# A change to a kernel

A Trainium2 kernel in Tile. Each change is traced through the code before it is run; then its result is given, and at the end why.

## The inputs

From the reference program:

~~~python
D_MODEL = 1024
BATCH = 1
SEQ = 1024
DEPTH = 1
HEAD_DIM = 64
RET_HEADS = 8
ATTN_HEADS = 8
ATTN_KV_HEADS = 2
ATTN_GROUP = ATTN_HEADS // ATTN_KV_HEADS
RET_WIDTH = RET_HEADS * HEAD_DIM
ATTN_WIDTH = ATTN_HEADS * HEAD_DIM
KV_WIDTH = ATTN_KV_HEADS * HEAD_DIM
MIX_WIDTH = RET_WIDTH + ATTN_WIDTH
IN_PROJ_WIDTH = 4 * RET_WIDTH + ATTN_WIDTH + 2 * KV_WIDTH
CHUNK = 128
WINDOW = 128
BLOCK = 128
PLE_DIM = 256
FFN_HIDDEN = ((8 * D_MODEL + 767) // 768) * 256
ALPHA = (2.0 * DEPTH) ** 0.25
BETA = (8.0 * DEPTH) ** -0.25
LN_EPS = 1e-5
GN_EPS = 1e-5
NEG_INF = -1e30
kernel_name = "hybrid_retention_swa_deepnorm_encoder"
_drawn_inputs = setup_inputs
def setup_inputs(seed: int = 0) -> dict:
    key = jax.random.key(seed)
    ks = jax.random.split(key, 18)
    nrm = lambda k, shape, scale: jax.random.normal(k, shape, jnp.float32) * scale
    base_log2 = -5.0 - jnp.arange(RET_HEADS, dtype=jnp.float32)
    return {
        "x": nrm(ks[0], (BATCH, SEQ, D_MODEL), 1.0),
        "p": nrm(ks[1], (DEPTH, BATCH, SEQ, PLE_DIM), 1.0),
        "w_in": nrm(ks[2], (DEPTH, D_MODEL, IN_PROJ_WIDTH), D_MODEL ** -0.5),
        "ret_decay_fwd": base_log2[None] + nrm(ks[3], (DEPTH, RET_HEADS), 0.1),
        "ret_decay_bwd": base_log2[None] + nrm(ks[4], (DEPTH, RET_HEADS), 0.1),
        "ret_gn_gain": 1.0 + nrm(ks[5], (DEPTH, RET_WIDTH), 0.02),
        "attn_sink": nrm(ks[6], (DEPTH, ATTN_HEADS), 0.5),
        "w_out": nrm(ks[7], (DEPTH, MIX_WIDTH, D_MODEL), BETA * MIX_WIDTH ** -0.5),
        "ln1_gain": 1.0 + nrm(ks[8], (DEPTH, D_MODEL), 0.02),
        "ln1_bias": nrm(ks[9], (DEPTH, D_MODEL), 0.02),
        "w_ffn_gate": nrm(ks[10], (DEPTH, D_MODEL, FFN_HIDDEN), D_MODEL ** -0.5),
        "w_ffn_up": nrm(ks[11], (DEPTH, D_MODEL, FFN_HIDDEN), D_MODEL ** -0.5),
        "w_ffn_down": nrm(ks[12], (DEPTH, FFN_HIDDEN, D_MODEL), BETA * FFN_HIDDEN ** -0.5),
        "w_ple_proj": nrm(ks[13], (DEPTH, PLE_DIM, D_MODEL), BETA * PLE_DIM ** -0.5),
        "w_ple_gate": nrm(ks[14], (DEPTH, D_MODEL, D_MODEL), D_MODEL ** -0.5),
        "ln2_gain": 1.0 + nrm(ks[15], (DEPTH, D_MODEL), 0.02),
        "ln2_bias": nrm(ks[16], (DEPTH, D_MODEL), 0.02),
    }
def setup_inputs(seed=0):
    import zlib
    import numpy as np
    out = dict(_drawn_inputs(seed))
    spreads = {}
    factors = {'ret_gn_gain': 8.0,
     'attn_sink': 8.0,
     'ln1_gain': 2.96,
     'ln1_bias': 2.809,
     'ln2_gain': 2.864,
     'ln2_bias': 2.858}
    for name, (base, spread) in spreads.items():
        noise = np.random.default_rng([zlib.crc32(name.encode()), seed]).standard_normal(out[name].shape)
        drawn = base * np.exp(spread * noise) if base else spread * noise
        out[name] = __import__('jax').numpy.asarray(drawn.astype(out[name].dtype))
    for name, factor in factors.items():
        out[name] = (out[name] * factor).astype(out[name].dtype)
    return out
~~~

## The kernel

This version passes the check below. Parts that the changes do not touch are left out, as marked.

~~~python
import concourse.bass as bass
import concourse.tile as tile
from concourse import mybir
F32 = mybir.dt.float32
F32R = mybir.dt.float32r
AF = mybir.ActivationFunctionType
ALU = mybir.AluOpType
AX = mybir.AxisListType
PSUM = bass.MemoryType.PSUM
P = 128
S = 1024
D = 1024
KT = D // P
NT = S // P
HF = 512
# ... lines 16 to 19 left out
EPS = 1e-5
NKT = 3 * P
WARM = 8
NSC = 4
# ... lines 24 to 26 left out
CH = 64
NONE = 72
NCH = S // CH
C_ID, C_QD, C_B64, C_BASE = 0, 128, 192, 256
C_KF, C_KB, C_MH, C_TWO = 640, 641, 642, 643
C_W = 644
C_MF, C_MB, C_BD = 644, 708, 772
def layer(tc, xT, xn, w_first, w_mt, w_rv, w_out, w_pg, w_pe, pT, w_gu, w_dn,
          consts, dec_b, dec_c, sink, gng, lnp, out):
    nc = tc.nc
    act, dve, pool, pe, sp = nc.scalar, nc.vector, nc.gpsimd, nc.tensor, nc.sync
# ... lines 38 to 40 left out
    cp = ent(tc.tile_pool(name="cp", bufs=1))
    ps = ent(tc.tile_pool(name="ps", bufs=2, space=PSUM))
    cstack = ent(contextlib.ExitStack())
    big = cstack.enter_context(tc.tile_pool(name="big", bufs=1))
    wp = cstack.enter_context(tc.tile_pool(name="wp", bufs=4))
    uid = [0]
    def nm(s):
        uid[0] += 1
        return f"{s}{uid[0]}"
    def bank(tag, shape=(P, HF)):
        tag = ROLE[tag]
        return ps.tile(list(shape), F32, tag=tag, bufs=NB[tag], name=nm("b" + tag))
    NB = {"mm": 2, "s": 2, "t": 2, "o": 2}
    ROLE = {t: t for t in NB}
# ... lines 55 to 69 stand in the diff
        if key in last:
            tc.add_manual_dep(ins.ins, last[key], mybir.DependencyInfo(
                mybir.DependencyClass.NoSync, mybir.DependencyReason.DATA), reason="accumulation order")
        last[key] = ins.ins.name
    def rawt(w):
        return wp.tile([P, w], F32, tag="raw", bufs=2, name=nm("raw"))
    def unit(src, pl=None, tag="w", cut=1):
        r = rawt(HF)
        sp.dma_start(r, src)
        t = (pl or wp).tile([P, 2, HF], F32R, tag=tag, bufs=4, name=nm("w"))
        split(r, t[:, 0, :], t[:, 1, :])
        return t
    def unit2(src, pl=None, tag="w"):
        r = rawt(2 * HF)
        sp.dma_start(r, src)
        ts = []
        for i in range(2):
            t = (pl or wp).tile([P, 2, HF], F32R, tag=tag, bufs=4, name=nm("w"))
            split(r[:, i * HF:(i + 1) * HF], t[:, 0, :], t[:, 1, :])
            ts.append(t)
        return ts
# ... lines 91 to 93 left out
        return big.tile(list(shape), dt, tag=tag or f"A{turnA[0] % 2}", bufs=4, name=nm(name))
    def big16(shape=(P, 2, 2, S)):
        return big.tile(list(shape), F32R, tag="H", bufs=4, name=nm("H"))
    bp = cstack.enter_context(contextlib.ExitStack())
    bpool = bp.enter_context(tc.tile_pool(name="bp", bufs=1))
    def bt(shape, tag, bufs=None, dt=F32):
        return bpool.tile(list(shape), dt, tag=tag, bufs=bufs, name=nm(tag))
# ... lines 101 to 112 left out
    with tc.manual_schedule(engines={mybir.EngineType.DVE, mybir.EngineType.SP}):
        for kt in range(KT):
# ... lines 115 to 118 left out
            if kt == 0:
                w0 = rawt(2 * HF)
                sp.dma_start(w0[:, :HF], w_first[0][:, :HF])
                for h in range(2):
                    sl = slice(h * HF, (h + 1) * HF)
# ... lines 124 to 139 left out
            for h in range(2):
                sl = slice(h * HF, (h + 1) * HF)
                split(r[:, sl], xt[:, 0, sl], xt[:, 1, sl])
            xs.append(xt)
            for m, h in ([(m, h) for m in range(4) for h in range(2)] if kt else [(m, h) for h in range(2) for m in range(4)]):
                sl = slice(h * HF, (h + 1) * HF)
                mm3(st[m, h], w[:, 0, m * P:(m + 1) * P], w[:, 1, m * P:(m + 1) * P],
                    xt[:, 0, sl], xt[:, 1, sl], kt == 0, kt == KT - 1)
    cst = cp.tile([P, C_W], F32, name="cst")
# ... lines 149 to 156 left out
    skb = cp.tile([P, 8], F32, name="skb")
    sp.dma_start(skb, sink.partition_broadcast(P))
    gn = cp.tile([P, 4], F32, name="gn")
# ... lines 160 to 167 left out
    dve.tensor_scalar(u_, t_, -1.0, 1.0, ALU.mult, ALU.add)
    act.activation(rr, u_, AF.Ln)
    dve.tensor_scalar(d_, u_, 1.0, None, ALU.subtract)
    dve.tensor_scalar(m_, d_, 0.0, None, ALU.is_equal)
    dve.tensor_tensor(d_, d_, m_, ALU.subtract)
    dve.tensor_tensor(rr, rr, m_, ALU.subtract)
    dve.reciprocal(m_, d_)
    dve.tensor_tensor(rr, rr, m_, ALU.mult)
    lg = cp.tile([P, 24], F32, name="lg")
    dve.scalar_tensor_tensor(lg, rr, -1.0, t_, ALU.mult, ALU.mult)
    nskb = cp.tile([P, 8], F32, name="nskb")
    dve.tensor_scalar(nskb, skb, -1.0, None, ALU.mult)
    kd = cp.tile([P, 2, 8], F32, name="kd")
    act.activation(kd[:, 0, :], lg[:, 0:8], AF.Exp, scale=cst[:, C_KF:C_KF + 1])
    act.activation(kd[:, 1, :], lg[:, 8:16], AF.Exp, scale=cst[:, C_KB:C_KB + 1])
    lq = cp.tile([P, 8], F32, name="lq")
    for d in range(2):
        pool.tensor_copy(lq[64 * d:64 * d + 64], lg[64 * d:64 * d + 64, 8 * d:8 * d + 8])
# ... lines 186 to 191 stand in the diff
        act.activation(rk[:, h * HF:(h + 1) * HF], b, AF.Copy, scale=0.125)
# ... lines 193 to 208 stand in the diff
    pairs = [new_pair()]
    k1 = [bt([P, S], f"k1{g}", dt=F32R) for g in range(2)]
    kz = [bt([P, S], f"kz{g}", dt=F32R) for g in range(2)]
    for g in range(2):
        pool.memset(kz[g][64 * (1 - g):64 * (1 - g) + 64, :].bitcast(F32), 0.0)
    for h in range(2):
        ev_aq(st[0, h], pairs[0][2], h, 0)
    for h in range(2):
        sl = slice(h * HF, (h + 1) * HF)
        b = st[1, h]
        for g in range(2):
            a = slice(64 * g, 64 * g + 64)
            z = slice(64 * (1 - g), 64 * (1 - g) + 64)
            act.activation(k1[g][a, sl], b[a], AF.Copy)
            dve.tensor_tensor(kz[g][a, sl], b[a], k1[g][a, sl].bitcast(F32), ALU.subtract)
            act.activation(k1[g][z, sl], b[a], AF.Copy)
    for h in range(2):
        ev_rk(st[2, h], pairs[0][0], h)
# ... lines 227 to 244 stand in the diff
            b, w = hold["b"], hold["w"][kt // 4]
            c = slice((kt % 4) * P, (kt % 4 + 1) * P)
            sl = slice(h * HF, (h + 1) * HF)
            mm3(b, w[:, 0, c], w[:, 1, c], xs[kt][:, 0, sl], xs[kt][:, 1, sl], kt == 0, kt == KT - 1)
            if kt == KT - 1:
                evac(b, h)
        return [load], [lambda h=h, kt=kt: step(h, kt) for h in range(2) for kt in range(KT)]
    def enqueue(tiles):
        def both(f, g):
            f()
            g()
        for f in tiles[0][0]:
            f()
        for n, (_, steps) in enumerate(tiles):
            if n + 1 < len(tiles):
                for k, f in enumerate(tiles[n + 1][0]):
                    steps[2 * k] = lambda f=f, g=steps[2 * k]: both(f, g)
            queue.extend(steps)
    av = bt([P, NT, P], "av")
    spare = [bt([P, S], "states")]
    avt = [spare[0][:, h * HF:(h + 1) * HF] for h in range(2)]
    def ev_av(b, h):
        dve.tensor_copy(avt[h], b)
    def av_turn(h):
# ... lines 269 to 271 left out
        act.activation(av[:, 4 * h:4 * h + 4, :], tb, AF.Copy)
    rv = bt([P, NT, HF], "rv")
    def proj_rv():
        wr = []
        def load(kt):
            r = rawt(HF)
# ... lines 278 to 285 stand in the diff
                hold["b"] = bank("mm")
            b = hold["b"]
            c = slice(t * P, (t + 1) * P)
            mm3(b, xs[kt][:, 0, c], xs[kt][:, 1, c], wr[kt][:, 0, :], wr[kt][:, 1, :], kt == 0, kt == KT - 1)
            if kt == KT - 1:
                g = b.rearrange("p (g e) -> p g e", e=64)
                sm = bt([P, 8], "sm", 2)
                dve.tensor_reduce(sm, g, AX.X, ALU.add, negate=True)
                dve.scalar_tensor_tensor(rv[:, t, :].rearrange("p (g e) -> p g e", e=64),
                                         sm.unsqueeze(2).to_broadcast([P, 8, 64]), 1.0 / 64, g,
                                         ALU.mult, ALU.add)
        return [lambda kt=kt: load(kt) for kt in range(KT)], \
            [lambda t=t, kt=kt: step(t, kt) for t in range(NT) for kt in range(KT)]
    decays = {}
    def decay_q(i):
# ... lines 301 to 312 stand in the diff
        t = bt([P, 2, NCH, CH], "states")
        pool.memset(t[0:64, :, 0, :], 0.0)
        pool.memset(t[64:128, :, NCH - 1, :], 0.0)
        return t
    def rows64(k):
        return slice(64 * k, 64 * k + 64)
    class Retention:
        def __init__(self, i, y, states):
            self.i, self.y, self.states = i, y, states
            self.rk, self.dq, _ = pairs[i]
            self.kdec, self.qq = [None, None], {}
            self.qd, self.dt = decays[i]
            self.U, self.sq = [None, None], [None, None]
        def keys(self, q):
# ... lines 327 to 331 left out
            for d in range(2):
                if q == 0:
                    self.kdec[d] = bt([P, NT, P], ("qq", "pt")[d])
                for h in range(2):
                    e = rows64(h)
                    act.activation(self.kdec[d][:, 4 * q:4 * q + 4, e], tb[:, :, e], AF.Copy,
                                   scale=kd[:, d, 2 * i + h:2 * i + h + 1])
# ... lines 339 to 341 left out
        def kv(self, d):
            b = [bank("ts"[d], (P, NT, CH)) for _ in range(2)]
            ns = [[n for n in range(NT) if 2 * n + t != (NCH - 1, 0)[d]] for t in range(2)]
            for n in range(NT):
                for t in range(2):
                    for h in range(2):
                        if n in ns[t]:
                            pe.matmul(b[t][rows64(h), n, :], self.kdec[d][rows64(t), n, rows64(h)], self.value(n, t, h),
                                      start=True, stop=True)
            self.U[d] = bt([P, NCH, CH], ("qq", "pt")[d]).rearrange("p (m t) v -> p m t v", t=2)
            for t in range(2):
                n0, m = ns[t][0], len(ns[t])
                to, frm = self.U[d][:, 0:m, t ^ d], b[t][:, n0:n0 + m]
                if t:
                    dve.tensor_copy(to, frm)
                else:
                    act.activation(to, frm, AF.Copy)
        def scan(self, d, part):
# ... lines 360 to 366 stand in the diff
                n, n1 = (m - 1 - k, m - k) if d else (k, k - 1)
                add(U[:, n, 1], U[:, n1, 1], two)
# ... lines 369 to 376 stand in the diff
            for n in range(NT):
                dq = self.dq[n // 4]
                for t in range(2):
                    for h in range(2):
                        c, q = n * P + CH * t, (n % 4) * P + CH * t
                        pe.matmul(bb[h][rows64(t), n, :], self.rk[rows64(h), c:c + CH], dq[rows64(h), h, q:q + CH],
                                  start=True, stop=True)
            for h in range(2):
                dve.tensor_tensor(pt[:, h], bb[h], self.dt[:, h, :].unsqueeze(1).to_broadcast([P, NT, CH]), ALU.mult)
        def queries(self, hh):
            if hh:
                qq = [bt([P, NT, CH], ("rb", "kv1")[h]) for h in range(2)]
            else:
                qq = bt([P, 2, NT, CH], "qq")
# ... lines 391 to 397 left out
        def out(self):
            self.o = o = [bank("o", (P, NT, CH)) for _ in range(2)]
            for c in range(NCH):
                n, t = divmod(c, 2)
                for h in range(2):
                    pe.matmul(o[t][rows64(h), n, :], self.states[:, h, c, :], self.qq[c // NT][h][:, c % NT, :],
                              start=n == 0, stop=False, skip_group_check=True)
            for n in range(NT):
                for t in range(2):
                    for h in range(2):
                        pe.matmul(o[t][rows64(h), n, :], self.value(n, t, h), self.pt[rows64(t), h, n, :],
                                  start=False, stop=True, skip_group_check=True)
        def evict(self, t):
            if t == 0:
                self.squares = bt([P, 2, HF], "qq"), bt([P, 2, HF], "pt", dt=F32R)
            o, lo = self.o[t], bt([P, HF], ("rb", "kv1")[t], dt=F32R)
            of = o.rearrange("p n c -> p (n c)")
            raw, hi = (x[:, t] for x in self.squares)
# ... lines 416 to 435 stand in the diff
                for h in range(2):
# ... lines 437 to 444 stand in the diff
    class Attention:
        def __init__(self, i, y):
            self.i, self.y, self.qs = i, y, pairs[i][2]
            self.st, self.sc, self.pt, self.o = {}, {}, {}, {}
        def scores(self, n):
            i, qs = self.i, self.qs
# ... lines 451 to 453 left out
            st_ = self.st[hh]
            lo, hi = span(n)
            nk = (hi - lo) * P
            tc0 = C_BASE + (lo - n + 1) * P
            qc = slice(n * P, (n + 1) * P)
            sc = self.sc[n] = [bt([P, NKT], "sc", NSC) for _ in range(2)]
            for g in range(2):
                b = bank("s")
                pe.matmul(b[:, :nk], qs[g][:, qc], k1[g][:, lo * P:hi * P], start=True, stop=False)
# ... lines 463 to 478 stand in the diff
            rows = r[0:8, 0:P]
            act.activation(rows, b, AF.Copy)
            def store():
                sp.dma_start(home, rows)
            def fetch():
                for g in range(2):
                    sp.dma_start(r[64 * g:64 * g + 64].rearrange("p (j q) -> p j q", j=4),
                                 home.rearrange("(j g) q -> g j q", g=2)[g].partition_broadcast(64))
            later.extend((ticks[0] + at, f) for at, f in zip(LAGA[1:], (store, fetch)))
        def turn(self, n):
            lo, hi = span(n)
            self.pt[n] = []
            for g in range(2):
                tb = bank("t", (P, 4, P))
                for kb in range(hi - lo):
                    pe.transpose(tb[:, kb, :], self.sc[n][g][:, kb * P:(kb + 1) * P], ident)
# ... lines 495 to 497 left out
                p_ = bt([P, 3, P], "ptr", 4)
# ... lines 499 to 502 left out
        def values(self, n):
            hh, j = divmod(n, 4)
            lo, hi = span(n)
            if j == 0:
                self.o[hh] = bank("o", (P, 4, P))
            for kb in range(hi - lo):
                for g in range(2):
                    pe.matmul(self.o[hh][64 * g:64 * g + 64, j, :], av[:, lo + kb, 64 * g:64 * g + 64],
                              self.pt[n][g][:, kb, :], start=kb == 0, stop=kb == hi - lo - 1)
            if j == 3:
                dve.tensor_tensor(self.half(hh), self.o[hh], self.half(hh), ALU.mult)
        def half(self, hh):
            return self.y[:, hh * HF:(hh + 1) * HF].rearrange("p (n c) -> p n c", n=4)
    dr = ent(tc.tile_pool(name="dr", bufs=1, space=bass.MemoryType.DRAM))
    rnd = dr.tile([8, P, 8], F32, name="rnd")
    adn = dr.tile([8, 8, P], F32, name="adn")
    pgd = dr.tile([7, 4, P, 2, HF], F32, name="pgd")
    ped = dr.tile([2, 2, P, 2, HF], F32, name="ped")
# ... lines 521 to 529 stand in the diff
            r = rawt(2 * HF) if raw is None else raw
            hold.append(r)
            if n < 2:
                for j in range(4):
                    sp.dma_start(r[:, j * 2 * P:(j + 1) * 2 * P], pT[4 * n + j])
            else:
                sp.dma_start(r, w_pe[n - 2])
        def step(j):
            o = ops[j]() if callable(ops[j]) else ops[j]
            put(hold[0][:, j * HF:(j + 1) * HF], o, ptd[2 * n + j] if n < 2 else ped[n - 2, j])
        return [(ticks[0] + at, f) for at, f in ((start, load), (at0, lambda: step(0)), (at1, lambda: step(1)))]
    def presplit_out(kt, ops, start, gap, raws=()):
        hold = []
        def load():
            for j in range(2):
                r = raws[j] if j < len(raws) else rawt(2 * HF)
                sp.dma_start(r, w_out[kt + 4 * j])
                hold.extend([r[:, :HF], r[:, HF:]])
# ... lines 548 to 558 stand in the diff
        n = [0]
        def load(k):
            for j in range(2):
                sp.dma_start((other if k == 1 else first)[j], w_pg[j, k])
        def steps(k):
            raw = other if k == 1 else first
            (a11, a21), (a12, a22) = ([raw[j][:, i, :] for i in range(2)] for j in range(2))
# ... lines 566 to 574 stand in the diff
                    s(3, a12, (a12, a12, a11, ALU.subtract))]
# ... lines 576 to 585 stand in the diff
            g()
        return both
    ys = [None] * 8
    def ytile(k):
        if ys[k] is None:
            ys[k] = a_tile([P, S], "y", "A0" if k < 4 else "A1")
        return ys[k]
    def project(i):
        hold = {}
        def get(k):
            if k not in hold:
                if k == 0:
                    hold[k] = bt([P, S], "rk", 2)
                elif k == 1:
                    hold[k] = [None, None]
                else:
                    hold[k] = [bt([P, S], "aq", 3, F32R) if (i, j) != (1, 0) else spare[1] for j in range(2)]
                if len(hold) == 3:
                    pairs.append((hold[0], hold[1], hold[2]))
            return hold[k]
        def rq_half(h):
            get(1)[h] = bt([P, 2, HF], f"rq{h}")
            return get(1)[h]
        return [mtile(3 * i - 2, lambda b, h: ev_rk(b, get(0), h)),
                mtile(3 * i - 1, lambda b, h: ev_rq(b, rq_half(h))),
                mtile(3 * i, lambda b, h: ev_aq(b, get(2), h, i))]
    def gate(i):
        def f(b, h):
# ... lines 614 to 621 stand in the diff
        done = n = 0
        for f in steps:
            if f is None:
                n += 1
                take(total * n // shares - done)
                done = total * n // shares
# ... lines 628 to 647 stand in the diff
        r = Retention(0, y0, states)
        K, M = (lambda q: (r.keys, q)), (lambda q: (r.norm, q))
# ... lines 650 to 657 stand in the diff
            r = Retention(i, ytile(2 * i), states)
            a = Attention(i, ytile(2 * i + 1))
            if i == 2:
                late = [ytile(6), ytile(7)]
                ops = [twin(late[1].bitcast(F32R)), twin(bt([P, S], "aq", 3, F32R))]
                side.extend(presplit_out(2, ops, 2, 3.4, late[:1]))
                side.extend(presplit_small(0, ops[::-1], 24, 31, 34.4) + presplit_small(1, ops[::-1], 31, 37.8, 41.2))
            elif i == 3:
# ... lines 666 to 668 left out
                def spare_op(k):
                    if not more:
                        more.append(twin(bt([P, S], "rk", 2, F32R)))
                    return more[0] if k % 2 else op
                side.extend(presplit_out(3, [op, op, op, op, lambda: spare_op(1), op, lambda: spare_op(1)], 3,
                                         (8, 13.5, 19, 24.5, 30, 33.5, 37), [rkx]))
                side.extend(presplit_small(2, [op, lambda: spare_op(1)], 40, 43.5, 46.5, rkx))
# ... lines 676 to 684 stand in the diff
        def first_loads():
            for kt in range(4):
                t = wp.tile([P, 2, HF], F32R, tag="w", bufs=4, name=nm("w")) if kt % 2 == 0 else \
                    wp.tile([P, 2, HF], F32R, tag="raw", bufs=2, name=nm("raw"))
# ... lines 689 to 695 stand in the diff
        return cpool.tile(list(shape), dt, tag=tag, bufs=bufs, name=nm(tag))
    ROLE.update(mm="t", t="mm")
    es1 = contextlib.ExitStack()
    es1.enter_context(tc.manual_schedule(engines={mybir.EngineType.PE, mybir.EngineType.SP}))
    halves = [slice(0, HF), slice(HF, S)]
    ytmp = [ct([P, HF], "sg", 2) for _ in range(2)]
    def mm3c(o, lh, ll, rh, rl, start, stop):
        pe.matmul(o, lh, rh, start=start, stop=False, skip_group_check=True)
        pe.matmul(o, lh, rl, start=False, stop=False, skip_group_check=True)
        pe.matmul(o, ll, rh, start=False, stop=stop, skip_group_check=True)
    nstream = [0]
    fetched = []
    def stream(src):
        nstream[0] += 1
        t = wp.tile([P, 2, HF], F32R, tag="w", bufs=4, name=nm("w")) if nstream[0] % 2 else ct([P, 2, HF], "u", 4, F32R)
        sp.dma_start(t.bitcast(F32), src)
        fetched.append(t)
# ... lines 713 to 717 left out
    def product(p, banks, first, stat, side=(), outer=False):
        w = operands(4)
        for kt in range(4 if outer else 0):
            for k in range(4):
                c = slice(k * P, (k + 1) * P)
                mm3c(banks[k], stat[:, 0, kt, c], stat[:, 1, kt, c], w[kt][:, 0, :], w[kt][:, 1, :], first and kt == 0, kt == 3)
            if kt < len(side):
                side[kt]()
        for k in range(0 if outer else 4):
            c = slice(k * P, (k + 1) * P)
            for kt in range(4):
                mm3c(banks[k], stat[:, 0, kt, c], stat[:, 1, kt, c], w[kt][:, 0, :], w[kt][:, 1, :], first and kt == 0, kt == 3)
            if k < len(side):
                side[k]()
    order = [0, 1, 2, 3, 4, 5, 7, 6]
# ... lines 733 to 735 left out
        for kt in range(4):
# ... lines 737 to 746 left out
    for kt in range(4):
        halfop(a11, kt, A(1, 1, kt))
    for kt in range(4):
# ... lines 750 to 800 left out
    HB = {}
# ... lines 802 to 816 left out
    es3.enter_context(tc.manual_schedule(engines={mybir.EngineType.DVE, mybir.EngineType.Activation, mybir.EngineType.Pool}))
# ... lines 818 to 821 left out
    def staggered(jobs, beside=()):
        jobs, waiting = list(jobs), []
        for n, (main, x, t, kt) in enumerate(jobs):
# ... lines 825 to 827 left out
            waiting.append((x, t, kt))
            if n < len(beside) and beside[n]:
                beside[n]()
            if n:
                lower(*waiting.pop(0))
        lower(*waiting.pop(0))
    def lower(x, t, kt):
        dve.tensor_tensor(t[:, 1, kt, :], x, t[:, 0, kt, :].bitcast(F32), ALU.subtract)
# ... lines 836 to 886 left out
    product(7, Z, False, s3o, [lambda k=k: side7(k) for k in range(4)])
# ... lines 888 to 896 left out
    def t_sums():
        for n in (1, 2, 3):
            TT[n] = big16((P, 2, 4, HF))
        hi = lambda i, j, c: HB[i, j][:, 0, c, :].bitcast(F32)
        lo = lambda i, j, c: HB[i, j][:, 1, c, :].bitcast(F32)
        hold = {}
# ... lines 903 to 909 left out
        def put(n, x, c):
            split(x, TT[n][:, 0, c, :], TT[n][:, 1, c, :])
        def span(q):
            return slice(2 * q, 2 * q + 2)
        def sums(n, q):
# ... lines 915 to 930 left out
        for kt in kts:
# ... lines 932 to 936 left out
    def embed(t, h, x, wpe, tag, pt):
# ... lines 938 to 944 left out
        sl = slice(h * HF, (h + 1) * HF)
# ... lines 946 to 962 left out
    product(1, X, True, HB[0, 0], [lambda k=k: to_hT(4 + k) for k in range(3)])
# ... lines 964 to 980 left out
        for kt in range(4):
# ... lines 982 to 1010 left out
    product(4, Y, False, TT[4], outer=True)
# ... lines 1012 to 1014 left out
    Q = HF // 2
# ... lines 1016 to 1029 left out
    def fine_right(p, places):
        R = RIGHT[p]
# ... lines 1032 to 1040 left out
        def make(q, left, right):
            def steps(x, c, us):
                def rows(pair):
                    return [v[:, c, :].bitcast(F32) for v in pair]
                subtract = lambda k: dve.tensor_tensor(x, x if k else rows(left)[0], rows(right or f[6])[k], ALU.subtract)
# ... lines 1046 to 1055 left out
    urgent, held = [], []
    class Piece:
        def __init__(self, slots, us, main=None, parts=None, then=None, behind=None):
# ... lines 1059 to 1080 left out
    class Pair:
# ... lines 1082 to 1085 left out
        def load(self, m, part=(0, 1)):
            for i in part:
                r = rawt(2 * HF) if i == 0 else ct([P, D], "ln", 2)
                sp.dma_start(r, w_gu[2 * self.n + i, m])
                for j in range(2):
                    self.raw[m, i, j] = r[:, j * HF:(j + 1) * HF]
        def sums(self, p, m):
# ... lines 1093 to 1107 left out
        def prep_fine(self, p, part):
# ... lines 1109 to 1111 left out
            def sums():
# ... lines 1113 to 1120 left out
            def put(q, src, beside=None):
                t, h = (f[beside][0], 1) if beside else (take_op(), 0)
                c = slice(h * Q, (h + 1) * Q)
                f[q] = t, h * Q
                return [(src, t[:, 0, c], t[:, 1, c])]
# ... lines 1126 to 1138 left out
        def mm_fine(self, p, part):
            if part == 0:
                self.fb[p] = [bank(TAGS[1 if p == 2 else 4]) for _ in range(2)]
            for q in FINE[part]:
# ... lines 1143 to 1145 left out
                hi, lo = frights[p][q]
# ... lines 1147 to 1183 left out
        def sums_down(self, k):
# ... lines 1185 to 1188 left out
            stores.append((k + wait, lambda: sp.dma_start(ad[self.n, 2, :, 0, :], s("c21"))))
            self.asum("c11", s("c21"), a("c22"), ALU.subtract)
            stores.append((k + wait, lambda: sp.dma_start(ad[self.n, 0], ev["c11"])))
            self.asum("c22", a("c22"), a("c21"), ALU.subtract)
            stores.append((k + wait, lambda: sp.dma_start(ad[self.n, 3], ev["c22"])))
# ... lines 1194 to 1245 left out
        after = {2: (0.62, 1.4), 5: (0.62, 1.4), 4: (0, 2.8), 3: (0.62, 2.1)}.get(p, (0, 0))[m]
# ... lines 1247 to 1253 left out
        after = (0.78, 0.36, 0.78, 1.4 if p == 2 else 3.5)[part]
# ... lines 1255 to 1274 left out
    for k, upto in enumerate((2, 4, 8, 12)):
        c = slice(k * P, (k + 1) * P)
        for kt in range(4):
# ... lines 1278 to 1333 left out
    def dprep(p, n):
        ops = []
# ... lines 1336 to 1347 left out
    accd, R, later = [], [], []
# ... lines 1349 to 1392 left out
    def scale(t):
# ... lines 1394 to 1430 left out
    def dpost(p, s, t):
        last = s == len(SEG) - 1
        b = dbank[s, GRP[p]][t]
        if p == 1:
            if s == 0:
                if t % 2 == 0:
                    R.append([wp.tile([P, 2, HF], F32, tag="w", bufs=4, name=nm("R")) for _ in range(2)])
# ... lines 1438 to 1549 left out
    ET = mybir.EngineType
    with tc.manual_schedule(engines={ET.PE, ET.DVE, ET.Activation, ET.Pool, ET.SP}):
        for _ in range(4):
            oslots.append(wp.tile([P, 2, HF], F32R, tag="w", bufs=4, name=nm("w")))
            oslots.append(ct([P, 2, HF], "u", 4, F32R))
        sums2.extend(a_tile([P, 2, HF], "sums") for _ in range(2))
# ... lines 1556 to 1566 left out
        for k in range(NG):
            gunits[k][1]()
            gunits[k][2]()
            if k in FINES:
                at = max([-1] + [i for i, x in enumerate(items) if x.right]) + 1
# ... lines 1572 to 1678 left out
~~~

## The check

Each version is built for the chip and then run in the instruction-level simulator with its race detector on. The run must end, and the outputs must be finite and agree with the reference within bounds. A version can fail by a data race, a semaphore race, a deadlock, NaN or inf, wrong values, a read of memory that it has not written, or a refusal by the build. The simulator fills memory that was never written with NaN and refuses most reads of bytes that still belong to an earlier tile. Tile gives a tile its slot at its first write; tiles of one tag take their slots in the order in which the code first writes them, while other ready work may be reordered; a deadlock over slots is found when the kernel is built. The race detector takes semaphore waits and drains, with what follows from them, as order. Queue order serves between TensorE's matmuls and transposes, except in the row-tile case below; on another engine it does not order a compute instruction's write after an earlier compute instruction's read, whatever the distance. It also counts as data races, when nothing orders them, two engines on one PSUM bank and 32-partition quadrant, reads included; two matmuls from different row tiles of one tiling mode into one bank and quadrant; and two Pool instructions in which different Q7 cores both read or both write the same 16 partitions, the cores being counted from each operand's start partition. A wait on an engine's compute instruction covers its earlier compute instructions. Most reads of SBUF or PSUM bytes last written under another tensor's name are refused, padding included.

## Change 1, to the kernel above

~~~diff
--- before.py
+++ after.py
@@ -55,15 +55,10 @@
     def split(raw, hi, lo):
         act.activation(hi, raw, AF.Copy)
         dve.tensor_tensor(lo, raw, hi.bitcast(F32), ALU.subtract)
-    recent = [None]
     def mm3(o, lh, ll, rh, rl, start, stop):
         pe.matmul(o, lh, rh, start=start, stop=False)
         pe.matmul(o, lh, rl, start=False, stop=False)
-        recent[0] = pe.matmul(o, ll, rh, start=False, stop=stop).ins.name
-    def behind(ins):
-        tc.add_manual_dep(ins.ins, recent[0], mybir.DependencyInfo(
-            mybir.DependencyClass.NoSync, mybir.DependencyReason.DATA), reason="order")
-        return ins
+        pe.matmul(o, ll, rh, start=False, stop=stop)
     last = {}
     def cmm(key, *args, **kw):
         ins = pe.matmul(*args, **kw)
@@ -186,6 +181,7 @@
     cd = cp.tile([P, 2, 8], F32, name="cd")
     for k in range(2):
         act.activation(cd[:, k], lg[:, 16:24], AF.Exp, scale=float(CH * (k + 1)))
+    live = [False]
     def slope(i, g):
         return 2.0 ** -(i + 4 * g + 1)
     def ev_rk(b, rk, h):
@@ -193,16 +189,24 @@
     def ev_rq(b, dq):
         dve.tensor_copy(dq[0:64, 0, :], b[0:64])
         act.activation(dq[64:128, 1, :], b[64:128], AF.Copy)
-        sp.dma_start(dq[64:128, 0, :], dq[0:64, 0, :])
-        sp.dma_start(dq[0:64, 1, :], dq[64:128, 1, :])
+        def swap():
+            sp.dma_start(dq[64:128, 0, :], dq[0:64, 0, :])
+            sp.dma_start(dq[0:64, 1, :], dq[64:128, 1, :])
+        if live[0]:
+            at(1.4, swap)
+        else:
+            swap()
     def ev_aq(b, qs, h, i):
         sl = slice(h * HF, (h + 1) * HF)
-        for g in range(2):
-            sc_ = -0.125 / slope(i, g)
-            a = slice(64 * g, 64 * g + 64)
-            z = slice(64 * (1 - g), 64 * (1 - g) + 64)
-            act.activation(qs[g][a, sl], b[a], AF.Copy, scale=sc_)
-            dve.scalar_tensor_tensor(qs[g][z, sl], b[a], sc_, qs[g][a, sl].bitcast(F32), ALU.mult, ALU.subtract)
+        for lower in range(2):
+            for g in range(2):
+                sc_ = -0.125 / slope(i, g)
+                a = slice(64 * g, 64 * g + 64)
+                z = slice(64 * (1 - g), 64 * (1 - g) + 64)
+                if lower:
+                    dve.scalar_tensor_tensor(qs[g][z, sl], b[a], sc_, qs[g][a, sl].bitcast(F32), ALU.mult, ALU.subtract)
+                else:
+                    act.activation(qs[g][a, sl], b[a], AF.Copy, scale=sc_)
     def new_pair():
         return (bt([P, S], "rk", 2), [bt([P, 2, HF], f"rq{h}") for h in range(2)],
                 [bt([P, S], "aq", 3, F32R) for _ in range(2)])
@@ -227,18 +231,37 @@
         ev_rq(st[3, h], pairs[0][1][h])
     queue = []
     later, side, ticks = [], [], [0]
+    def at(dt, f):
+        later.append((ticks[0] + dt, f))
+    def due(upto):
+        while True:
+            x = min((x for what in (later, side) for x in what if x[0] <= upto), key=lambda x: x[0], default=None)
+            if x is None:
+                return
+            (later if x in later else side).remove(x)
+            x[1]()
     def take(k):
         for _ in range(min(k, len(queue))):
             queue.pop(0)()
             ticks[0] += 1
-            for what in (later, side):
-                for x in [x for x in what if x[0] <= ticks[0]]:
-                    what.remove(x)
-                    x[1]()
+            due(ticks[0])
     def mtile(idx, evac):
         hold = {}
         def load():
-            hold["w"] = unit2(w_mt[idx])
+            r = rawt(2 * HF)
+            sp.dma_start(r, w_mt[idx])
+            ws = hold["w"] = []
+            def upper(i):
+                ws.append(wp.tile([P, 2, HF], F32R, tag="w", bufs=4, name=nm("w")))
+                act.activation(ws[i][:, 0, :], r[:, i * HF:(i + 1) * HF], AF.Copy)
+            def lower(i):
+                dve.tensor_tensor(ws[i][:, 1, :], r[:, i * HF:(i + 1) * HF], ws[i][:, 0, :].bitcast(F32), ALU.subtract)
+            for i in range(2):
+                for k, f in enumerate((upper, lower)):
+                    if live[0]:
+                        at(5 + 2 * i + k, lambda f=f, i=i: f(i))
+                    else:
+                        f(i)
         def step(h, kt):
             if kt == 0:
                 hold["b"] = bank("mm")
@@ -278,8 +301,9 @@
             sp.dma_start(r, w_rv[kt])
             t = a_tile([P, 2, HF], "A", "A1" if kt < 4 else "A0", F32R) if kt < 6 else \
                 bt([P, 2, HF], ("pt", "qq")[kt - 6], dt=F32R)
-            split(r, t[:, 0, :], t[:, 1, :])
             wr.append(t)
+            at(2.5, lambda: act.activation(t[:, 0, :], r, AF.Copy))
+            at(3.5, lambda: dve.tensor_tensor(t[:, 1, :], r, t[:, 0, :].bitcast(F32), ALU.subtract))
         hold = {}
         def step(t, kt):
             if kt == 0:
@@ -301,12 +325,12 @@
         qd = bt([P, 2, CH], "qd")
         decays[i] = qd, bt([P, 2, CH], "dt")
         for h in range(2):
-            behind(act.activation(qd[:, h, :], cst[:, C_QD:C_QD + CH], AF.Exp, scale=lq[:, 2 * i + h:2 * i + h + 1]))
+            act.activation(qd[:, h, :], cst[:, C_QD:C_QD + CH], AF.Exp, scale=lq[:, 2 * i + h:2 * i + h + 1])
     def decay_k(i, h):
         e = bt([P, 2, CH], "sq", 1)
         for d in range(2):
-            behind(act.activation(e[:, d, :], cst[:, C_B64:C_B64 + CH], AF.Exp,
-                                  scale=lg[:, 8 * d + 2 * i + h:8 * d + 2 * i + h + 1]))
+            act.activation(e[:, d, :], cst[:, C_B64:C_B64 + CH], AF.Exp,
+                                  scale=lg[:, 8 * d + 2 * i + h:8 * d + 2 * i + h + 1])
         pool.tensor_tensor(e, e, masks, ALU.mult)
         pool.tensor_tensor(decays[i][1][:, h, :], e[:, 0, :], e[:, 1, :], ALU.add)
     def state_tile():
@@ -360,7 +384,7 @@
             i, m, U = self.i, NT - 1, self.U[d]
             one, two = (cd[:, k, 4 * d + i:4 * d + i + 1] for k in range(2))
             def add(to, frm, by):
-                behind(dve.scalar_tensor_tensor(to, frm, by, to, ALU.mult, ALU.add))
+                dve.scalar_tensor_tensor(to, frm, by, to, ALU.mult, ALU.add)
             if part == 0:
                 add(U[:, 0:m, 1], U[:, d:m + d, 0], one)
             for k in (range(1, 4), range(4, m))[part]:
@@ -369,8 +393,10 @@
             if part:
                 add(U[:, 1 - d:NT - d, 0], U[:, 0:m, 1], one)
                 U = U.rearrange("p m t v -> p (m t) v")
-                for h in range(2):
-                    sp.dma_start(self.states[rows64(d), h, 1 - d:NCH - d, :], U[rows64(h), 0:NCH - 1, :])
+                def move():
+                    for h in range(2):
+                        sp.dma_start(self.states[rows64(d), h, 1 - d:NCH - d, :], U[rows64(h), 0:NCH - 1, :])
+                at(2, move)
         def scores(self):
             pt = self.pt = bt([P, 2, NT, CH], "pt")
             bb = [bank("s", (P, NT, CH)) for _ in range(2)]
@@ -416,20 +442,20 @@
             act.activation(raw, of, AF.Square)
             act.activation(hi, of, AF.Square)
             act.activation(self.half(t), o, AF.Copy)
-            dve.tensor_tensor(lo, raw, hi.bitcast(F32), ALU.subtract)
+            at(1 + 1.5 * t, lambda: dve.tensor_tensor(lo, raw, hi.bitcast(F32), ALU.subtract))
             self.sq[t] = hi, lo
         def norm(self, t):
             b = self.o[t].rearrange("p n c -> p (n c)")
             for k in range(2):
                 pe.matmul(b[0:NONE], ones, self.sq[t][k], start=k == 0, stop=k == 1)
             row = bt([2, HF], ("rb", "kv1")[t])
-            behind(dve.tensor_scalar(row, b[0:2], 1.0 / 64, EPS, ALU.mult, ALU.add))
-            sm, r, home = bt([P, 2, 8], "sn", 1), bt([P, HF], ("rb", "kv1")[t]), rnd[2 * self.i + t]
+            dve.tensor_scalar(row, b[0:2], 1.0 / 64, EPS, ALU.mult, ALU.add)
+            sm, r, home = bt([P, 2, 8], "sn", 2), bt([P, HF], ("rb", "kv1")[t]), rnd[2 * self.i + t]
             def spread():
                 for h in range(2):
                     sp.dma_start(sm[64 * h:64 * h + 64, 0], row[h:h + 1].rearrange("o (q e) -> o q e", e=8))
             def power():
-                behind(pool.tensor_tensor(sm[:, 1], sm[:, 0], cst[:, C_MH:C_MH + 1].to_broadcast([P, 8]), ALU.pow))
+                pool.tensor_tensor(sm[:, 1], sm[:, 0], cst[:, C_MH:C_MH + 1].to_broadcast([P, 8]), ALU.pow)
             def store():
                 sp.dma_start(home, sm[:, 1])
             def fetch():
@@ -437,8 +463,8 @@
                     sp.dma_start(r[64 * h:64 * h + 64], home[64 * h:64 * h + 64].rearrange("q e -> (q e)").partition_broadcast(64))
             def scaled():
                 y = self.half(t)
-                behind(dve.scalar_tensor_tensor(y, y, gn[:, self.i:self.i + 1], r.rearrange("p (n c) -> p n c", c=CH),
-                                                ALU.mult, ALU.mult))
+                dve.scalar_tensor_tensor(y, y, gn[:, self.i:self.i + 1], r.rearrange("p (n c) -> p n c", c=CH),
+                                                ALU.mult, ALU.mult)
             later.extend((ticks[0] + at, f) for at, f in zip(LAGS, (spread, power, store, fetch, scaled)))
     def span(n):
         return max(n - 1, 0), min(n + 2, NT)
@@ -463,16 +489,20 @@
                 pe.matmul(b[:, :nk], qs[g][:, qc], kz[g][:, lo * P:hi * P], start=False, stop=True)
                 dve.tensor_tensor_reduce(sc[g][:, :nk], cst[:, tc0:tc0 + nk], b[:, :nk], slope(i, g),
                                          nskb[:, 2 * i + g:2 * i + g + 1], ALU.add, ALU.min, st_[:, 0, j, g:g + 1])
-            for g in range(2):
-                act.activation(sc[g][:, :nk], sc[g][:, :nk], AF.Exp, bias=st_[:, 0, j, g:g + 1], scale=-1.0,
-                               accum_out=st_[:, 2, j, g:g + 1])
+            def exps():
+                for g in range(2):
+                    act.activation(sc[g][:, :nk], sc[g][:, :nk], AF.Exp, bias=st_[:, 0, j, g:g + 1], scale=-1.0,
+                                   accum_out=st_[:, 2, j, g:g + 1])
+            at(1, exps)
             if j < 3:
                 return
             def sums():
                 for g in range(2):
-                    behind(act.activation(st_[:, 1, :, g], st_[:, 0, :, g], AF.Exp, bias=skb[:, 2 * i + g:2 * i + g + 1]))
-                behind(dve.tensor_tensor(st_[:, 2], st_[:, 2], st_[:, 1], ALU.add))
-                behind(dve.reciprocal(st_[:, 3], st_[:, 2]))
+                    act.activation(st_[:, 1, :, g], st_[:, 0, :, g], AF.Exp, bias=skb[:, 2 * i + g:2 * i + g + 1])
+                at(0.5, total)
+            def total():
+                dve.tensor_tensor(st_[:, 2], st_[:, 2], st_[:, 1], ALU.add)
+                dve.reciprocal(st_[:, 3], st_[:, 2])
             later.append((ticks[0] + LAGA[0], sums))
         def spread(self, hh, b):
             r, home = self.y[:, hh * HF:(hh + 1) * HF], adn[2 * self.i + hh]
@@ -521,9 +551,9 @@
     ptd = dr.tile([4, P, 2, HF], F32, name="ptd")
     wod = dr.tile([7, 4, P, 2, HF], F32, name="wod")
     def put(x, o, dst):
-        behind(act.activation(o[:, 0, :], x, AF.Copy))
-        behind(dve.tensor_tensor(o[:, 1, :], x, o[:, 0, :].bitcast(F32), ALU.subtract))
-        sp.dma_start(dst, o.bitcast(F32))
+        act.activation(o[:, 0, :], x, AF.Copy)
+        at(1, lambda: dve.tensor_tensor(o[:, 1, :], x, o[:, 0, :].bitcast(F32), ALU.subtract))
+        at(2.6, lambda: sp.dma_start(dst, o.bitcast(F32)))
     def presplit_small(n, ops, start, at0, at1, raw=None):
         hold = []
         def load():
@@ -548,11 +578,11 @@
         def step(p, k, k2, i):
             x, o = hold[k], ops[i % len(ops)]
             if k2 is not None:
-                behind(dve.tensor_tensor(x, x, hold[k2], ALU.add))
-            put(x, o() if callable(o) else o, wod[p - 1, kt])
+                dve.tensor_tensor(x, x, hold[k2], ALU.add)
+            at(k2 is not None, lambda: put(x, o() if callable(o) else o, wod[p - 1, kt]))
         todo = ((1, 0, None), (2, 2, None), (3, 3, None), (5, 0, 1), (7, 1, 3), (6, 0, 3), (4, 0, 2))
-        at = gap if isinstance(gap, tuple) else [start + 5 + gap * i for i in range(7)]
-        return [(ticks[0] + start, load)] + [(ticks[0] + at[i], lambda i=i, a=a: step(*a, i)) for i, a in enumerate(todo)]
+        when = gap if isinstance(gap, tuple) else [start + 5 + gap * i for i in range(7)]
+        return [(ticks[0] + start, load)] + [(ticks[0] + when[i], lambda i=i, a=a: step(*a, i)) for i, a in enumerate(todo)]
     def presplit_gate():
         first, other = ([a_tile([P, 2, HF], "pre", t) for _ in range(2)] for t in ("A1", "A0"))
         ops = [a_tile([P, 2, HF], "pro", "A1", F32R) for _ in range(2)]
@@ -566,9 +596,10 @@
             def s(p, x, *sums):
                 def f():
                     for a in sums:
-                        behind(dve.tensor_tensor(*a))
-                    put(x, ops[n[0] % 2], pgd[p - 1, k])
-                    n[0] += 1
+                        dve.tensor_tensor(*a)
+                    at(len(sums), lambda: put(x, ops[p_ % 2], pgd[p - 1, k]))
+                p_ = n[0]
+                n[0] += 1
                 return f
             return [s(1, a11), s(4, a22), s(2, a12), s(5, a22, (a22, a21, a22, ALU.add)),
                     s(7, a21, (a21, a11, a21, ALU.subtract)), s(6, a11, (a11, a22, a11, ALU.subtract)),
@@ -576,10 +607,10 @@
         load(0)
         load(1)
         k0, k1, k2, k3 = map(steps, range(4))
-        k1[0] = pair_of(k1[0], lambda: load(2))
-        k3[0:0] = [lambda: load(3), lambda: None]
-        at = [2 + 2.8 * k for k in range(14)] + [60 + 1.9 * k for k in range(7)] + [73 + 1.9 * k for k in range(9)]
-        return [(ticks[0] + t, f) for t, f in zip(at, k0 + k1 + k2 + k3, strict=True)]
+        k1[1] = pair_of(k1[1], lambda: load(2))
+        k3[0:0] = [lambda: load(3)]
+        when = [2 + 3.1 * k for k in range(14)] + [49.5 + 3.1 * k for k in range(7)] + [70.5] + [72.9 + 2.75 * k for k in range(7)]
+        return [(ticks[0] + t, f) for t, f in zip(when, k0 + k1 + k2 + k3, strict=True)]
     def pair_of(f, g):
         def both():
             f()
@@ -614,8 +645,10 @@
             s = bt([P, HF], "sq", 1)
             sl = slice(h * HF, (h + 1) * HF)
             act.activation(s, b, AF.Tanh, scale=0.5)
-            dve.scalar_tensor_tensor(s, s, 1.0, b, ALU.add, ALU.mult)
-            dve.scalar_tensor_tensor(ys[2 * i][:, sl], s, 0.5, ys[2 * i][:, sl], ALU.mult, ALU.mult)
+            def product():
+                dve.scalar_tensor_tensor(s, s, 1.0, b, ALU.add, ALU.mult)
+                dve.scalar_tensor_tensor(ys[2 * i][:, sl], s, 0.5, ys[2 * i][:, sl], ALU.mult, ALU.mult)
+            at(0.6, product)
         return mtile(10 + i, f)
     def run(steps, total):
         shares = steps.count(None)
@@ -628,20 +661,22 @@
             else:
                 f[0](*f[1:])
     F = None
-    with tc.manual_schedule(engines={mybir.EngineType.PE}):
-        enqueue([mtile(0, ev_av), proj_rv(), *project(1), *project(2), *project(3), gate(0), gate(1), gate(2), gate(3)])
+    enqueue([mtile(0, ev_av), proj_rv(), *project(1), *project(2), *project(3), gate(0), gate(1), gate(2), gate(3)])
+    live[0] = True
+    ET = mybir.EngineType
+    with tc.manual_schedule(engines={ET.PE, ET.DVE, ET.Activation, ET.Pool, ET.SP}):
         spare.append(bt([P, S], "aq", 3, F32R))
         twin = lambda t: t.rearrange("p (a b) -> p a b", a=2)
         ops = [twin(spare[1]), a_tile([P, 2, HF], "pro", "A0", F32R)]
         side.extend(presplit_out(0, ops, 17.5, 4))
-        side.extend(presplit_out(1, ops, 44, 4, spare[:1]))
+        side.extend(presplit_out(1, ops, 48.5, 3.6, spare[:1]))
         a = Attention(0, ytile(1))
         sco, trn, val = (lambda n: (a.scores, n)), (lambda n: (a.turn, n)), (lambda n: (a.values, n))
         run([F, F, sco(0), F, sco(1), F], 16)
         run([F, (av_turn, 0), (av_turn, 1), F, trn(0), sco(2), F, trn(1), sco(3), F, val(0), val(1), trn(2), sco(4), F,
              trn(3), sco(5), F, val(2), val(3), trn(4), sco(6), F, trn(5), sco(7), F, val(4), val(5), trn(6), (decay_q, 0),
              F, trn(7), (decay_k, 0, 0), F, val(6), val(7), (decay_k, 0, 1), F], 64)
-        assert not side and not later
+        assert not side
         y0 = ytile(0)
         side.extend(presplit_gate())
         states = state_tile()
@@ -650,8 +685,8 @@
         Q = lambda q: (r.queries, q)
         C, E = (lambda d: (r.kv, d)), (lambda t: (r.evict, t))
         S_ = lambda d, part: (r.scan, d, part)
-        run([K(0), F, K(1), F, F, C(0), C(1), F, S_(0, 0), S_(0, 1), F, S_(1, 0), S_(1, 1), F, F, F, Q(0), F, (r.scores,), Q(1), F, F,
-             (r.out,), E(0), E(1), F, (decay_q, 1), F, M(0), (decay_k, 1, 0), F, (decay_k, 1, 1), M(1)], 48)
+        run([K(0), F, K(1), F, C(0), C(1), F, S_(0, 0), S_(0, 1), F, S_(1, 0), S_(1, 1), F, Q(0), F, (r.scores,), F, Q(1), F, F,
+             (r.out,), E(0), E(1), F, (decay_q, 1), F, M(0), (decay_k, 1, 0), F, (decay_k, 1, 1), F, M(1), F], 48)
         V = []
         for i in range(1, NPAIR):
             assert i == 1 or not side, len(side)
@@ -676,9 +711,9 @@
                 side.extend(presplit_small(3, [op, lambda: spare_op(1)], 46, 50, 53))
             G = [(f, i + 1, *x) for f, x in ((decay_q, ()), (decay_k, (0,)), (decay_k, (1,)))] if i + 1 < NPAIR else \
                 [(lambda: None,)] * 3
-            run([K(0), F, K(1), sco(0), F, *V, C(0), C(1), F, sco(1), S_(0, 0), F, trn(0), sco(2), S_(0, 1), F, trn(1),
-                 sco(3), S_(1, 0), F, val(0), val(1), S_(1, 1), F, trn(2), sco(4), F, trn(3), sco(5), Q(0), F, val(2), val(3),
-                 (r.scores,), F, trn(4), sco(6), Q(1), F, trn(5), sco(7), F, (r.out,), E(0), E(1), F, G[0], F, M(0), G[1], F,
+            run([K(0), F, K(1), sco(0), F, *V, C(0), C(1), F, sco(1), S_(0, 0), S_(0, 1), F, trn(0), sco(2), S_(1, 0), S_(1, 1), F,
+                 trn(1), sco(3), F, val(0), val(1), Q(0), F, trn(2), sco(4), F, trn(3), (r.scores,), F, sco(5), Q(1), F,
+                 val(2), val(3), F, trn(4), sco(6), F, trn(5), sco(7), F, (r.out,), E(0), E(1), F, G[0], F, M(0), G[1], F,
                  val(4), val(5), G[2], F, trn(6), M(1), F, trn(7), F], 48)
             V = [val(6), val(7)]
         first_ops = []
@@ -689,7 +724,8 @@
                 sp.dma_start(t.bitcast(F32), wod[0, kt])
                 first_ops.append(t)
         run([*V, F, (first_loads,), F, F, F], 16)
-        assert not side and not later
+        assert not side
+        due(1e9)
     bp.close()
     cpool = cstack.enter_context(tc.tile_pool(name="cpool", bufs=1, reuse_waits="tile"))
     def ct(shape, tag, bufs=None, dt=F32):
~~~

### Trace

1. The hunks in order.
- `behind` and `recent` go; `mm3` becomes three plain matmuls.
- `live`, `ev_rq` and `ev_aq`: the swap DMAs on `rq0`/`rq1` are deferred, and the `aq` writes are regrouped.
- `at` and `due` are new; `take` now calls `due(ticks[0])`.
- `mtile.load`: raw tile (tag `raw`, 2 slots), two `w` tiles, split deferred to +5..+8.
- `proj_rv.load`: split at +2.5 and +3.5.
- `decay_*`, `scan`: `behind` removed; the move into `states` comes at +2.
- `evict`: `lo` subtraction at +1 and +2.5. `norm`: `sn` goes to 2 slots.
- Attention: `exps` at +1, `total` +0.5 after `sums`.
- `put`: high half now, low half +1, store +2.6.
- `presplit_out`, `presplit_gate`: new times; a `put` follows its sums by one tick.
- `gate`: product at +0.6.
- `run` lists reordered; the block becomes manual on five engines; `due(1e9)` at the end.

2. Names. Is a deferred call broken by a rebinding of `at`? The loops `for at, f in zip(...)` are generator-local. The late `at = max(...)` and `accd, R, later = [], [], []` run after `due(1e9)` has emptied the list. `lower` and `product` in `mtile` and `gate` are local. The printed uses of `behind` as a function are all replaced; left-out lines cannot be judged.

3. The clock. `queue.pop(0)()` runs with `ticks[0]` = T, then T+1, then `due(T+1)`. A step popped at T with `at(0.6)` is emitted in the same loop trip. So the `gate` product is emitted before any later `run` step can write tag `sq`, which has one slot. Closed by `due(ticks[0])` directly after the increment. A callback inside `due` at tick T with `at(1)` is emitted at `due(T+1)`, sorted by its time.

Totals: 16 + 64 + 48 + 3·48 + 16 = 288. The queue holds 16 + 64 + 3·48 + 64 = 288 steps. The `run` calls begin at ticks 0, 16, 80, 128, 176, 224, 272.

4. `proj_rv` loads sit on the even steps of `mtile(0)`: load k at tick 2k. The high half is emitted in `due(2k+3)`, the low half in `due(2k+4)`, and load k+2 is popped after that. Two `raw` slots suffice. Load 7: 16.5 and 17.5, thus ticks 17 and 18. `presplit_out(0, ops, 17.5, 4)` loads at 17.5 too; `min` keeps the first of equals and `later` is scanned first, so the low half precedes it. All eight operands are split before the first kt = 7 matmul at tick 23.

5. `mtile` for `project(1)` loads at tick 16 and its last low half is at 24. `presplit_out(0)` needs two raw tiles at tick 18, so its second DMA waits on the DVE instruction of tick 24. Does that instruction need something behind this DMA on SP? It needs the earlier `w_mt` DMA and the ACT copy of tick 23. The first `put` reads `hold[0]`, the first raw tile. No cycle.

The raw tile that `mtile` asks for at 208 is similar. `presplit_small(0)` ends with its low half at 212, and its operand's earlier store is emitted in `due(208)`, before the pop that issues the load. No cycle is shown.

6. `presplit_out` reuses `hold` in place. Does an add overwrite a half still to be subtracted? Gaps are at least 3.3, and a step takes add, +1, +1. Step 3 adds into `hold[0]`, last used by step 0. Closed. `presplit_out(1)` at 48.5 is due at tick 49, ahead of the last low half at 49.0 of `presplit_out(0)`; it asks for one raw tile plus `spare[0]`. The second raw tile was last read at tick 47, so its slot is free.

7. `presplit_gate` is called at tick 80. Buffers: `load(k)` writes `(other if k == 1 else first)[j]`, and `steps(k)` reads `raw = other if k == 1 else first`. So k = 0, 2 and 3 share `first`; no new tile is made per load.

Times: seven steps each for k0, k1, k2; `k3[0:0] = [lambda: load(3)]` makes eight; 29 in all. `when` has 14 + 7 + 1 + 7 = 29, so `strict=True` holds.

8. First reuse: does `load(2)` overwrite `first` before k0 ends? k0's last step is 2 + 3.1·6 = 20.6, so 100.6, emitted at tick 101. It is `s(3, a12, (a12, a12, a11, ALU.subtract))`, one sum, so `at(len(sums), ...)` gives the `put` at 102 and the low half at 103. `load(2)` hangs on `k1[1]`, index 8: 26.8, thus 106.8, tick 107. It follows the last read. Closed.

9. Second reuse: `load(3)` into `first` against the end of k2. k2's last step: 49.5 + 3.1·6 = 68.1, thus 148.1, emitted in `due(149)`. There the sum `a12 = a12 - a11` is issued and `at(1, ...)` sets the `put` for 150.0.

In `due(150)`, `act.activation(o[:, 0, :], x, AF.Copy)` is issued, and `at(1, lambda: dve.tensor_tensor(o[:, 1, :], x, ...))` is set for 151.0.

`load(3)` stands at 80 + 70.5 = 150.5. It is above 150, so it is not taken in `due(150)`. In `due(151)` the candidates are 150.5 and 151.0, and `min` takes 150.5 first. Hence `sp.dma_start(first[j], w_pg[j, 3])` is issued in code before the subtraction that reads `x`, which is `a12` in `first[1]`.

10. What follows? Tile takes dependencies from code order: the DMA waits for the ACT read, and the subtraction waits for the DMA. No race and no cycle; the subtraction reads the `a12` of k = 3. The low half becomes new `a12` minus the high half of old `a12 - a11`. High plus low is then about the raw `a12` of k = 3 in place of `a12 - a11` of k = 2. This goes to `pgd[2, 2]` at tick 153.

Could the pair be harmless? k3's own steps read fresh `first` from 152.9 on, so they are right, but `pgd[2, 2]` is written only once. It is one quarter of the contraction of the third product of the PLE gate, and the error is as large as the weights (deviation 1/32), not a rounding residue. All bytes are written and finite.

11. Remaining places. `evict`'s low half at +1 and +2.5 precedes `norm`, two `F` shares later. `states` moves at +2 precede `r.out` by several shares. `exps` at +1 precede `turn`, at least one share (two or more ticks) later. ACT, DVE and Pool operands keep their memories. `LAGA` and `LAGS` are left out, so the place of `total` before its reader cannot be checked.

12. Weighing. The misordered `load(3)` is certain on every schedule, since the code order itself is wrong; the data is finite, ordered and written. A slot deadlock remains possible through left-out lines, but none is shown. Forecast: the build succeeds, the run ends, and the outputs differ from the reference through `pgd[2, 2]`.

Verdict before the run: it gives wrong values (chance of passing: 6 in 100).

### Result

The version passed the check.

## Why change 1 passed

A near version deadlocked:

~~~text
DeadlockException: Deadlock detected!
Tile H612_4068 (needed by I-4076, InstActivation from kernel.py::56) is waiting for a slot of tag 'H' of pool 'big' (bufs=4); all of that tag's slots are held by H16_96, H20_165, H24_232, H28_299.
Tile rq0195_1375 (needed by I-1376, InstTensorCopy from kernel.py::190) is waiting for a slot of tag 'rq0' of pool 'bp' (bufs=1); all of that tag's slots are held by rq036_407.
Tile bmm205_1466 (needed by I-1467, InstMatmult from kernel.py::59) is waiting for a slot of tag 'mm' of pool 'ps' (bufs=2); all of that tag's slots are held by bmm192_1326, bmm196_1380.
[cut]
~~~

From that version to this one (the hunks that bear on the fault; 3 others are left out):

~~~diff
--- before.py
+++ after.py
@@ -687,6 +686,6 @@
         C, E = (lambda d: (r.kv, d)), (lambda t: (r.evict, t))
         S_ = lambda d, part: (r.scan, d, part)
-        run([K(0), F, K(1), F, F, C(0), C(1), F, S_(0, 0), S_(0, 1), F, S_(1, 0), S_(1, 1), F, F, F, Q(0), F, (r.scores,), Q(1), F, F,
-             (r.out,), E(0), E(1), F, (decay_q, 1), F, M(0), (decay_k, 1, 0), F, (decay_k, 1, 1), M(1)], 48)
+        run([K(0), F, K(1), F, C(0), C(1), F, S_(0, 0), S_(0, 1), F, S_(1, 0), S_(1, 1), F, Q(0), F, (r.scores,), F, Q(1), F, F,
+             (r.out,), E(0), E(1), F, (decay_q, 1), F, M(0), (decay_k, 1, 0), F, (decay_k, 1, 1), F, M(1), F], 48)
         V = []
         for i in range(1, NPAIR):
@@ -713,7 +712,7 @@
             G = [(f, i + 1, *x) for f, x in ((decay_q, ()), (decay_k, (0,)), (decay_k, (1,)))] if i + 1 < NPAIR else \
                 [(lambda: None,)] * 3
-            run([K(0), F, K(1), sco(0), F, *V, C(0), C(1), F, sco(1), S_(0, 0), F, trn(0), sco(2), S_(0, 1), F, trn(1),
-                 sco(3), S_(1, 0), F, val(0), val(1), S_(1, 1), F, trn(2), sco(4), F, trn(3), sco(5), Q(0), F, val(2), val(3),
-                 (r.scores,), F, trn(4), sco(6), Q(1), F, trn(5), sco(7), F, (r.out,), E(0), E(1), F, G[0], F, M(0), G[1], F,
+            run([K(0), F, K(1), sco(0), F, *V, C(0), C(1), F, sco(1), S_(0, 0), S_(0, 1), F, trn(0), sco(2), S_(1, 0), S_(1, 1), F,
+                 trn(1), sco(3), F, val(0), val(1), Q(0), F, trn(2), sco(4), F, trn(3), (r.scores,), F, sco(5), Q(1), F,
+                 val(2), val(3), F, trn(4), sco(6), F, trn(5), sco(7), F, (r.out,), E(0), E(1), F, G[0], F, M(0), G[1], F,
                  val(4), val(5), G[2], F, trn(6), M(1), F, trn(7), F], 48)
             V = [val(6), val(7)]
~~~

The single `rq0` slot was the tightest place found. The code's rule: `ev_rq` writes a new `rq0` tile, so when DVE runs in code order no reader of the old tile may depend on DVE work emitted after that write; emitting the last reader earlier makes sure of it as long as neither that reader nor anything it depends on, directly or through its engine's code order, waits for a slot whose release depends on later DVE work.

The rq tile of `project(1)` occupies queue steps 96 to 111, and step 103 (h = 0, kt = 7) calls `ev_rq`. The run starting at tick 80 has 14 shares of 48 steps. Here `(r.scores,)`, which reads both halves through `self.dq[n // 4]`, follows six shares: 20 steps, tick 100, before the write.

In the near version Q(0) follows eight shares (27 steps) and `(r.scores,)` nine (30 steps, tick 110). The copy stands first on DVE, waiting for a slot whose readers are emitted after it (the matmuls of `scores` are on PE; the body of `queries`, which Q(0) calls, is left out). The message matches: `rq0195_1375`, needed by an InstTensorCopy, waits on `rq036_407`. The `mm` and `H` waits are likely consequences.

The later run has its rq write at step 23. The near version has 18 shares there and placed scores after `48*9//18` = 24 steps; this one has 19 shares and places it after `48*8//19` = 20.

Before the change only PE was manually scheduled, so DVE was not held to code order.

On a chip. No chip run of this version is shown, and a pass in the simulator leaves that open.

The trace in hindsight. No step visited the single `rq0` slot against `run`. Step 5 tested slots only for `raw`, and step 11 used the reordered lists only for other pairs, though the share counts and queue indices can be counted from the printed code.

Steps 9 and 10 made the forecast. Recounting gives the same emission order: `load(3)` at 150.5 is taken before the low half at 151.0 in `due(151)`. The pass does not show that order to be harmless or explain it. What step 10 assumed unchecked is "as large as the weights", taken as a breach of the output bounds; those bounds are not printed, and no output error was derived. The passing version has those lines, so either the error stays within bounds or something unprinted intervenes; not run.

Step 12's "certain" therefore covered the emission order, not a failed check.

To carry over. When a block becomes manually scheduled on more engines, convert each `run` list into step counts and check, for every one-slot tag, that the old tile's last reader is emitted before the next tile's first write. An operand error must be carried to the output bound before it is called a failure.
